# A change to a kernel

A Trainium2 kernel in Tile for eight cores. Each change is traced through the code before it is run; then its result is given, and at the end why.

## The inputs

From the reference program:

~~~python
D_MODEL = 1024
BATCH = 1
SEQ = 256
DEPTH = 2
N_MIXERS = 2
N_SUB = 3
EPS = 1e-6
HG_KDIM = 128
HG_HEADS = D_MODEL // HG_KDIM
HG_VDIM = D_MODEL // HG_HEADS
HG_F = HG_HEADS * HG_KDIM
HG_CHUNK = 64
GM_FFN = 6 * D_MODEL
GM_HALF = GM_FFN // 2
GM_GROUPS = 8
GM_GDIM = GM_HALF // GM_GROUPS
GM_CHUNK = 128
D_FF = ((8 * D_MODEL // 3 + 127) // 128) * 128
N_HGRN = (DEPTH + 1) // 2
N_GMLP = DEPTH // 2
kernel_name = "hybrid_hgrn2_gmlp_macaron_adaln"
_drawn_inputs = setup_float32
def setup_float32(seed: int = 0) -> dict:
    key = jax.random.key(0)
    ks = jax.random.split(key, 24)
    f32 = jnp.float32
    def nrm(k, shape, s):
        return s * jax.random.normal(k, shape, f32)
    return {
        "x": nrm(ks[0], (BATCH, SEQ, D_MODEL), 1.0),
        "c": nrm(ks[1], (BATCH, D_MODEL), 1.0),
        "ada_w": nrm(ks[2], (DEPTH, D_MODEL, 3 * N_SUB * D_MODEL), 0.5 * D_MODEL ** -0.5),
        "ada_b": nrm(ks[3], (DEPTH, 3 * N_SUB * D_MODEL), 0.02),
        "norm_pre": 1.0 + nrm(ks[4], (DEPTH, N_SUB, D_MODEL), 0.02),
        "norm_post": 1.0 + nrm(ks[5], (DEPTH, N_SUB, D_MODEL), 0.02),
        "ffn_w_in": nrm(ks[6], (DEPTH, 2, D_MODEL, 2 * D_FF), D_MODEL ** -0.5),
        "ffn_w_out": nrm(ks[7], (DEPTH, 2, D_FF, D_MODEL), D_FF ** -0.5),
        "hg_w_in": nrm(ks[8], (N_HGRN, D_MODEL, 2 * HG_F + 2 * D_MODEL), D_MODEL ** -0.5),
        "hg_w_out": nrm(ks[9], (N_HGRN, D_MODEL, D_MODEL), D_MODEL ** -0.5),
        "hg_out_norm": 1.0 + nrm(ks[10], (N_HGRN, HG_VDIM), 0.02),
        "hg_lb": nrm(ks[11], (DEPTH + 1, HG_F), 0.1),
        "gm_w_in": nrm(ks[12], (N_GMLP, D_MODEL, GM_FFN), D_MODEL ** -0.5),
        "gm_b_in": nrm(ks[13], (N_GMLP, GM_FFN), 0.02),
        "gm_ln_g": 1.0 + nrm(ks[14], (N_GMLP, GM_HALF), 0.02),
        "gm_ln_b": nrm(ks[15], (N_GMLP, GM_HALF), 0.02),
        "gm_w_s": nrm(ks[16], (N_GMLP, GM_GROUPS, GM_CHUNK, GM_CHUNK), GM_CHUNK ** -0.5),
        "gm_b_s": 1.0 + nrm(ks[17], (N_GMLP, GM_GROUPS, GM_CHUNK), 0.02),
        "gm_w_out": nrm(ks[18], (N_GMLP, GM_HALF, D_MODEL), GM_HALF ** -0.5),
    }
def setup_float32(seed=0):
    import zlib
    import numpy as np
    out = dict(_drawn_inputs(seed))
    spreads = {}
    factors = {'norm_pre': 4.254,
     'norm_post': 5.616,
     'hg_out_norm': 7.929,
     'hg_lb': 8.0,
     'gm_b_in': 8.0,
     'gm_ln_g': 8.0,
     'gm_ln_b': 8.0,
     'gm_b_s': 8.0}
    for name, (base, spread) in spreads.items():
        noise = np.random.default_rng([zlib.crc32(name.encode()), seed]).standard_normal(out[name].shape)
        drawn = base * np.exp(spread * noise) if base else spread * noise
        out[name] = __import__('jax').numpy.asarray(drawn.astype(out[name].dtype))
    for name, factor in factors.items():
        out[name] = (out[name] * factor).astype(out[name].dtype)
    return out
def setup_inputs():
    return {k: jnp.asarray(v).astype(jnp.bfloat16) for k, v in setup_float32(0).items()}
~~~

## The kernel

This version passes the check below.

~~~python
import ml_dtypes
import numpy as np
import concourse.bass as bass
from concourse import mybir
BF = mybir.dt.bfloat16
F32 = mybir.dt.float32
I32 = mybir.dt.int32
ACTF = mybir.ActivationFunctionType
OP = mybir.AluOpType
AX = mybir.AxisListType
ALL = ("core_a", "core_b", "hbm")
EPS = 1e-6
RSQRT_MAGIC = float(0x5F3759DF)
NCH = 8
FF = 352
KT = (128, 128, 96)
GC = 384
BIG = 2.0 ** 62
WINDOW = 3
FREE = 14
def input_shard_spec():
    return {
        "c": (None, ALL),
        "ada_w": (None, ALL, None),
        "ffn_w_out": (None, None, ALL, None),
        "hg_w_out": (None, ALL, None),
        "hg_lb": (None, ALL),
        "gm_ln_g": (None, ALL),
        "gm_ln_b": (None, ALL),
        "gm_w_s": (None, ALL, None, None),
        "gm_b_s": (None, ALL, None),
        "gm_w_out": (None, ALL, None),
    }
def _tables():
    n = 128
    t = np.arange(n)[None, :]
    s = np.arange(n)[:, None]
    G = np.zeros((n, 9, n), np.float32)
    M = np.zeros((n, 8, n), np.float32)
    for l in range(7):
        L = 2 << l
        same = (t // L) == (s // L)
        mid = (t // L) * L + L // 2
        right = t >= mid
        G[:, l] = np.where(right, (s >= mid) & (s <= t), (s > t) & (s < mid)) & same
        M[:, l] = same & right & (s < mid)
    G[:, 7] = s > t
    G[:, 8] = s <= t
    M[:, 7] = s == t
    ident = np.eye(n, dtype=np.float32)
    tri = (s <= t).astype(np.float32)
    stat = (t // 8 == s // 8) / 1024.0
    tab = np.concatenate([ident, tri, stat, G.reshape(n, -1), M.reshape(n, -1)], axis=1)
    return tab.astype(ml_dtypes.bfloat16)
def kernel(tc, ins, outs):
    nc = tc.nc
    x, out = ins["x"], outs[0]
    pid = nc.sync.partition_id()
    tab_d = nc.inline_tensor(_tables(), name="tables")
    E = mybir.EngineType
    pe, act, dve, pool, sp = nc.tensor, nc.scalar, nc.vector, nc.gpsimd, nc.sync
    with (
        tc.sbuf_pool(name="cst", bufs=1) as cp,
        tc.sbuf_pool(name="wts", bufs=1) as wp,
        tc.sbuf_pool(name="xch", bufs=1) as xp,
        tc.sbuf_pool(name="wk", bufs=2) as wk,
        tc.psum_pool(name="ps", bufs=1) as pp,
    ):
        a2a = [[xp.tile([128, 8, 128], BF, name=f"a2a{s}{h}") for h in range(2)] for s in range(6)]
        agb = [[xp.tile([128, 8, NCH, 16], BF, name=f"ag{s}{h}") for h in range(2)] for s in range(6)]
        modb = [xp.tile([128, 8, 24], F32, name=f"mod{i}") for i in range(6)]
        ag0 = [xp.tile([128, 8, NCH, 16], BF, name=f"agx{h}") for h in range(2)]
        lnst = [xp.tile([128, 8, 3], F32, name=f"lnst{h}") for h in range(2)]
        shared = [t[:] for p in a2a for t in p] + [t[:] for p in agb for t in p]
        shared += [t[:] for t in modb + ag0 + lnst]
        with (
            tc.collective(replica_groups=[list(range(8))], shared_outs=shared, sems=34) as cc,
            tc.manual_schedule(engines={E.PE, E.Activation, E.DVE, E.Pool, E.SP}),
        ):
            sems = list(cc.sems)
            last = [None]
            def mm(*a, **k):
                last[0] = pe.matmul(*a, **k)
            def tr(*a, **k):
                last[0] = pe.transpose(*a, **k)
            def send(dst, src, **pat):
                sem = sems.pop()
                inc = cc.remote_dma_broadcast_einops(dst, src, remote_sem=sem, **pat)
                cc.wait_inc(sem, inc, acquire=[dst])
            flow = []
            queue = []
            def bulk(dst, src):
                if lazy[0]:
                    queue.append((dst, src))
                    return
                d = sp.dma_start(out=dst, in_=src)
                if len(flow) >= WINDOW and len(flow) > FREE:
                    tc.add_manual_dep(d.ins, flow[-WINDOW].ins.name, mybir.DependencyInfo(
                        mybir.DependencyClass.Sync, mybir.DependencyReason.DATA), reason="load window")
                if gate[0] is not None:
                    tc.add_manual_dep(d.ins, gate[0].ins.name, mybir.DependencyInfo(
                        mybir.DependencyClass.Sync, mybir.DependencyReason.DATA), reason="queue order")
                    gate[0] = None
                flow.append(d)
            lazy = [False]
            gate = [None]
            def pump(n):
                for dst, src in queue[:n]:
                    d = sp.dma_start(out=dst, in_=src)
                    tc.add_manual_dep(d.ins, last[0].ins.name, mybir.DependencyInfo(
                        mybir.DependencyClass.Sync, mybir.DependencyReason.DATA), reason="load pace")
                del queue[:n]
            ada = {}
            def load_ada(i, eng=None):
                ada[i] = wp.tile([128, 3072], BF, name=f"ada{i}", tag="ada", bufs=3)
                src = ins["ada_w"][i // 3, :, (i % 3) * 3072:(i % 3 + 1) * 3072]
                if eng is not None:
                    eng.dma_start(out=ada[i][:], in_=src)
                else:
                    for k in range(4):
                        bulk(ada[i][:, k * 768:(k + 1) * 768], src[:, k * 768:(k + 1) * 768])
            load_ada(0, act)
            c_sb = cp.tile([128, 1], BF, name="c_sb")
            sp.dma_start(out=c_sb[:], in_=ins["c"][0].rearrange("(p o) -> p o", o=1))
            tab = cp.tile([128, 384 + 17 * 128], BF, name="tab")
            sp.dma_start(out=tab[:, 0:384], in_=tab_d[:, 0:384])
            xo = cp.tile([128, 2, 128], BF, name="xo")
            for h in range(2):
                sp.dma_start(out=xo[:, h, :], in_=x[0, bass.ds(pid * 16 + h * 128, 16), :].rearrange("t (c d) -> (t c) d", d=128))
            prm = cp.tile([96, 128], BF, name="prm")
            sp.dma_start(out=prm[0:48, :], in_=ins["norm_pre"].rearrange("l s (c d) -> (l s c) d", d=128))
            sp.dma_start(out=prm[48:96, :], in_=ins["norm_post"].rearrange("l s (c d) -> (l s c) d", d=128))
            adab = [cp.tile([72, 128], BF, name=f"adab{l}") for l in range(2)]
            sp.dma_start(out=adab[0][:], in_=ins["ada_b"][0].rearrange("(c d) -> c d", d=128))
            lbn = cp.tile([128, 3, 128], BF, name="lbn")
            sp.dma_start(out=lbn[:], in_=ins["hg_lb"].rearrange("(o a) b -> o a b", o=1).broadcast_to([128, 3, 128]))
            w_in = {}
            w_out = {}
            def load_ffn(i):
                l, j = i // 2, i % 2
                wi = wp.tile([128, NCH, 2, FF], BF, name=f"wi{i}", tag="wi", bufs=2)
                for q in range(4 if i == 0 else 0):
                    a, k = q // 2, q % 2 * 4
                    bulk(wi[:, k:k + 4, a, :], ins["ffn_w_in"][l, j, k * 128:(k + 4) * 128, a * 8 * FF:(a + 1) * 8 * FF]
                         .rearrange("(k p) e -> p k e", p=128)[:, :, bass.ds(pid * FF, FF)])
                for k in range(NCH if i > 0 else 0):
                    bulk(wi[:, k], ins["ffn_w_in"][l, j, k * 128:(k + 1) * 128, :]
                         .rearrange("p (a e) -> p a e", a=2)[:, :, bass.ds(pid * FF, FF)])
                w_in[i] = wi
                if i > 0:
                    load_out(i)
            def load_out(i):
                l, j = i // 2, i % 2
                wo = wp.tile([128, 3, 1024], BF, name=f"wo{i}", tag="wo", bufs=2)
                for k in range(3):
                    for q in range(2):
                        bulk(wo[0:KT[k], k, q * 512:(q + 1) * 512], ins["ffn_w_out"][l, j, k * 128:k * 128 + KT[k], q * 512:(q + 1) * 512])
                w_out[i] = wo
            load_ffn(0)
            ident = tab[:, 0:128]
            tri = tab[:, 128:256]
            Gt = tab[:, 384:384 + 9 * 128]
            Mt = tab[:, 384 + 9 * 128:384 + 17 * 128].rearrange("p (l t) -> p l t", t=128)
            onesV = cp.tile([128, 128], BF, name="onesV")
            dve.memset(onesV[:], 1.0 / 128)
            ones1 = cp.tile([128, 128], BF, name="ones1")
            dve.memset(ones1[:], 1.0)
            epsc = cp.tile([128, 1], F32, name="epsc")
            dve.memset(epsc[:], EPS)
            nhalf = cp.tile([128, 1], F32, name="nhalf")
            dve.memset(nhalf[:], -0.5)
            def act_tables(name):
                act.preload_act_table_set(name)
            SILU, LN_EXP, GELU = "silu_and_others", "natural_log_exp_and_others", "gelu_apprx_tanh_and_others"
            identf = cp.tile([128, 128], F32, name="identf")
            statf = cp.tile([128, 128], F32, name="statf")
            act_tables(LN_EXP)
            ce = cp.tile([128, 1], F32, name="ce")
            act.activation(ce[:], c_sb[:], ACTF.Exp, scale=-1.0)
            dve.tensor_scalar(ce[:], ce[:], 1.0, None, OP.add)
            dve.reciprocal(ce[:], ce[:])
            cond = cp.tile([128, 1], BF, name="cond")
            dve.tensor_tensor(cond[:], ce[:], c_sb[:], OP.mult)
            dve.tensor_copy(statf[:], tab[:, 256:384])
            dve.tensor_copy(identf[:], ident)
            def warm(dst, n):
                for _ in range(n):
                    mm(dst, ident, ident, start=True, stop=True)
            def idle(q, n):
                warm(pp.tile([128, 128], F32, name="ps_w", tag=f"y{q}")[:], n)
            def ada_mm(i):
                ps = pp.tile([128, 24], F32, name="ps_ada", tag="st")
                for j in range(24):
                    mm(ps[:, j:j + 1], ada[i][:, j * 128:(j + 1) * 128], cond[:], start=True, stop=True)
                sb = wk.tile([128, 24], F32, name="ada_sb")
                act.copy(sb[:], ps[:])
                send(modb[i][:], sb[:], repeat="R p f -> S p R f")
            def rows_to_cols(src, rows, name, tag="st"):
                ps = pp.tile([128, rows], BF, name="ps_rt", tag=tag)
                tr(ps[:], src, tab[0:rows, 0:rows])
                sb = cp.tile([128, rows], F32, name=name)
                dve.tensor_copy(sb[:], ps[:])
                return sb
            coefs = {}
            def mods_dve(i):
                eng = dve if i == 0 else pool
                red = wk.tile([128, 24], F32, name="mods_r")
                dve.tensor_reduce(red[:], modb[i][:].rearrange("p r j -> p j r"), AX.X, OP.add)
                m = cp.tile([128, 24], F32, name=f"mods{i}")
                eng.tensor_tensor(m[:], red[:], adabT[i // 3][:, (i % 3) * 24:(i % 3 + 1) * 24], OP.add)
                ac = wk.tile([128, 2, NCH], F32, name="ac")
                eng.tensor_scalar(m[:, 8:16], m[:, 8:16], 1.0, None, OP.add)
                eng.tensor_tensor(ac[:, 0, :], m[:, 8:16], prmT[:, i * 8:i * 8 + 8], OP.mult)
                eng.tensor_tensor(ac[:, 1, :], m[:, 16:24], prmT[:, 48 + i * 8:56 + i * 8], OP.mult)
                coefs[i] = [ac, m[:, 0:8]]
            def mods_bc(i):
                ac = coefs[i][0]
                acb = wk.tile([128, 2, 16, NCH], F32, name="acb", tag="acb", bufs=1)
                src = ac[:].unsqueeze(2).broadcast_to([128, 2, 16, NCH])
                if i == 1:
                    act.copy(acb[:], src)
                else:
                    pool.tensor_copy(acb[:], src)
                coefs[i].append(acb)
            def mods_pe(i):
                acb = coefs[i][2]
                ps = pp.tile([128, 2, 128], F32, name="ps_ac", tag="st")
                for j in range(2):
                    mm(ps[:, j, :], acb[:, j].rearrange("p t c -> p (t c)"), identf[:], start=True, stop=True)
                tb = wk.tile([128, 2, 128], F32, name="act")
                act.copy(tb[:], ps[:])
                coefs[i] = (tb[:, 0, :], coefs[i][1], tb[:, 1, :])
            def bc_ch(ap):
                return ap.unsqueeze(2).broadcast_to([128, NCH, 16])
            def row_sq(src, ss):
                jk = wk.tile([128, 128], BF, name="c_sq")
                act.activation(jk[:], src, ACTF.Square, accum_out=ss)
            def tok_mean(ss, n, name):
                ps = pp.tile([128, n], F32, name="ps_st", tag="st")
                mm(ps[:], statf[:], ss, start=True, stop=True)
                return ps
            def rsqrt(v, name):
                y = wk.tile([128, 1], F32, name=name)
                pool.tensor_tensor(y[:], v, nhalf[:], OP.pow)
                return y
            h_now = {}
            def publish(s, h, hb):
                buf = agb[s][h] if s >= 0 else ag0[h]
                send(buf[:], hb, repeat="R p c t -> S p R c t")
                h_now[h] = lambda ch: buf[:, :, ch, :]
            def contig(s, h, hc):
                dve.tensor_copy(hc[:].rearrange("p c (r t) -> p r c t", t=16), agb[s][h][:])
            adabT = [None, None]
            xres = [cp.tile([128, 128], F32, name=f"xres{h}") for h in range(2)]
            ss0 = [wk.tile([128, 1], F32, name="c_s0") for h in range(2)]
            for h in range(2):
                row_sq(xo[:, h, :], ss0[h][:])
            ada_mm(0)
            vsq = [[cp.tile([128, 1], F32, name=f"vsq{h}{q}") for q in range(2)] for h in range(2)]
            r0 = []
            for h in range(2):
                ps = pp.tile([128, 1], F32, name="ps_r0", tag=f"o{h}")
                mm(ps[:], statf[:], ss0[h][:], start=True, stop=True)
                dve.tensor_scalar(vsq[h][0][:], ps[:], EPS, None, OP.add)
                r0.append(rsqrt(vsq[h][0][:], "r0"))
            prmT = rows_to_cols(prm[:], 96, "prmT")
            adabT[0] = rows_to_cols(adab[0][:], 72, "adabT0")
            half = prmT[:, 48:96].rearrange("p (l s c) -> p l s c", l=2, s=3)
            for j in (0, 2):
                dve.tensor_scalar(half[:, :, j, :], half[:, :, j, :], 0.5, None, OP.mult)
            xr, pt0 = [], []
            for h in range(2):
                xr.append(wk.tile([128, 128], BF, name="c_hs"))
                act.activation(xr[h][:], xo[:, h, :], ACTF.Copy, scale=r0[h][:])
                pt0.append(pp.tile([128, 128], F32, name="ps_pt", tag=f"y{h}"))
                mm(pt0[h][:], xr[h][:], ident, start=True, stop=True)
            hg_keep = {}
            mods_dve(0)
            for h in range(2):
                pt = pt0[h][:].rearrange("p (t c) -> p c t", t=16)
                ha = wk.tile([128, NCH, 16], F32, name="c_xa")
                dve.tensor_tensor(ha[:], pt, bc_ch(coefs[0][0][:, 0, :]), OP.mult)
                hb = wk.tile([128, NCH, 16], BF, name="c_hb")
                gate[0] = dve.tensor_tensor(hb[:], ha[:], bc_ch(coefs[0][1]), OP.add)
                publish(-1, h, hb[:])
            load_out(0)
            sp.dma_start(out=adab[1][:], in_=ins["ada_b"][1].rearrange("(c d) -> c d", d=128))
            onm = cp.tile([128, 1], BF, name="onm")
            sp.dma_start(out=onm[:], in_=ins["hg_out_norm"][0].rearrange("(p o) -> p o", o=1))
            load_ada(1)
            hwi = wp.tile([128, NCH, 4, 128], BF, name="hwi")
            for k in range(NCH):
                bulk(hwi[:, k], ins["hg_w_in"][0, k * 128:(k + 1) * 128, :]
                     .rearrange("p (f e) -> p f e", f=4)[:, :, bass.ds(pid * 128, 128)])
            for q in range(2):
                n = 17 * 64
                bulk(tab[:, 384 + q * n:384 + (q + 1) * n], tab_d[:, 384 + q * n:384 + (q + 1) * n])
            hwo = wp.tile([128, 1024], BF, name="hwo")
            bulk(hwo[:], ins["hg_w_out"][0])
            gbu = cp.tile([3, 128], BF, name="gbu")
            sp.dma_start(out=gbu[:], in_=ins["gm_b_in"][0, bass.ds(pid * GC, GC)].rearrange("(a b) -> a b", b=128))
            gbv = cp.tile([1, GC], BF, name="gbv")
            sp.dma_start(out=gbv[:], in_=ins["gm_b_in"][:, bass.ds(pid * GC + 8 * GC, GC)])
            glg = cp.tile([128, GC], BF, name="glg")
            sp.dma_start(out=glg[:], in_=ins["gm_ln_g"].broadcast_to([128, GC]))
            glb = cp.tile([1, GC], BF, name="glb")
            sp.dma_start(out=glb[:], in_=ins["gm_ln_b"][:, :])
            gws = cp.tile([128, 128], BF, name="gws")
            sp.dma_start(out=gws[:], in_=ins["gm_w_s"][0, 0])
            gbs = cp.tile([1, 128], BF, name="gbs")
            sp.dma_start(out=gbs[:], in_=ins["gm_b_s"][0])
            lazy[0] = True
            load_ada(2)
            load_ffn(1)
            load_ada(3)
            load_ffn(2)
            load_ada(4)
            gwi = wp.tile([128, NCH, 2, GC], BF, name="gwi")
            for k in range(NCH):
                bulk(gwi[:, k], ins["gm_w_in"][0, k * 128:(k + 1) * 128, :]
                     .rearrange("p (a e) -> p a e", a=2)[:, :, bass.ds(pid * GC, GC)])
            gwo = wp.tile([128, 3, 1024], BF, name="gwo")
            for k in range(3):
                for q in range(2):
                    bulk(gwo[:, k, q * 512:(q + 1) * 512], ins["gm_w_out"][0, k * 128:(k + 1) * 128, q * 512:(q + 1) * 512])
            load_ada(5)
            load_ffn(3)
            lb_max = cp.tile([128, 128], F32, name="lb_mx")
            dve.tensor_tensor(lb_max[:], lbn[:, 0, :], lbn[:, 1, :], OP.max)
            dve.tensor_tensor(lb_max[:], lb_max[:], lbn[:, 2, :], OP.max)
            lb_e = cp.tile([128, 3, 128], F32, name="lb_e")
            dve.tensor_tensor(lb_e[:], lbn[:], lb_max[:].unsqueeze(1).broadcast_to([128, 3, 128]), OP.subtract)
            act.activation(lb_e[:], lb_e[:], ACTF.Exp)
            hg_keep["e"] = lb_e
            act_tables(SILU)
            mods_bc(0)
            for h in range(2):
                dve.tensor_copy(xres[h][:], xo[:, h, :])
            evac = [None]
            def emit_out(s, h, lhs, rhs, parts):
                po = [pp.tile([128, 4, 128], F32, name="ps_o", tag=f"o{b}") for b in range(2)]
                src = wk.tile([128, 8, 16, NCH], BF, name="a2a_src")
                n = len(parts)
                def unit(kt):
                    for b in range(2):
                        for d in range(4):
                            mm(po[b][:, d, :], lhs(kt, b * 4 + d), rhs(kt), start=(kt == 0 and d == 0), stop=(kt == n - 1 and d == 3), skip_group_check=True)
                        if kt < n - 1:
                            continue
                        o_v = po[b][:].rearrange("p c (s t) -> p s t c", t=16)
                        s_v = src[:, :, :, b * 4:b * 4 + 4]
                        if b == 0:
                            dve.tensor_copy(s_v, o_v)
                        else:
                            evac[0] = act.copy(s_v, o_v)
                    if kt == n - 1:
                        send(a2a[s][h][:], src[:].rearrange("p s t c -> p s (t c)"), rearrange="R p S f -> S p R f")
                return [lambda kt=kt: unit(kt) for kt in range(n)]
            def ffn_units(i, s, h):
                hid = [wk.tile([128, 128], BF, name=f"hid{j}") for j in range(3)]
                pab = [None] * 3
                def w_unit(j, ab):
                    n = KT[j]
                    if ab == 0:
                        pab[j] = pp.tile([128, 2, 128], F32, name="ps_ab", tag=f"ab{j}")
                    p = pab[j]
                    if j == 0 and ab == 0:
                        warm(p[:, 0, :], 26 if s == 0 and h == 0 else 4)
                    for k in range(NCH):
                        mm(p[0:n, ab, :], w_in[i][:, k, ab, j * 128:j * 128 + n], h_now[h](k), start=(k == 0), stop=(k == NCH - 1))
                def post(j):
                    n, p = KT[j], pab[j]
                    e = wk.tile([128, 128], F32, name="f_e")
                    act.activation(e[0:n, :], p[0:n, 0, :], ACTF.Silu)
                    dve.tensor_tensor(hid[j][0:n, :], e[0:n, :], p[0:n, 1, :], OP.mult)
                o = emit_out(s, h, lambda kt, ch: w_out[i][0:KT[kt], kt, ch * 128:(ch + 1) * 128],
                             lambda kt: hid[kt][0:KT[kt], :], KT)
                u = {f"{'ab'[ab]}{j}": (lambda j=j, ab=ab: w_unit(j, ab)) for j in range(3) for ab in range(2)}
                u.update({f"p{j}": (lambda j=j: post(j)) for j in range(3)})
                u.update({f"w{j}": o[j] for j in range(3)})
                return u
            def hg_setup_b():
                e = hg_keep["e"]
                sm = cp.tile([128, 128], F32, name="lb_s")
                dve.tensor_tensor(sm[:], e[:, 0, :], e[:, 1, :], OP.add)
                dve.tensor_tensor(sm[:], sm[:], e[:, 2, :], OP.add)
                dve.reciprocal(sm[:], sm[:])
                lb = cp.tile([128, 128], F32, name="lb_n")
                dve.tensor_tensor(lb[:], e[:, 0, :], sm[:], OP.mult)
                oml = cp.tile([128, 128], F32, name="oml_n")
                dve.tensor_scalar(oml[:], lb[:], -1.0, 1.0, OP.mult, OP.add)
                lbh = cp.tile([128, 128], BF, name="lb_h")
                dve.tensor_copy(lbh[:], oml[:])
                lbl = cp.tile([128, 128], BF, name="lb_l")
                dve.tensor_tensor(lbl[:], oml[:], lbh[:], OP.subtract)
                hg_keep["hl"] = (lb, lbh, lbl)
            def hg_setup_c():
                lb, lbh, lbl = hg_keep["hl"]
                ps = pp.tile([128, 128], F32, name="ps_lb", tag="st")
                mm(ps[:, 0:1], lbh[:], ident[:, 0:1], start=True, stop=False)
                mm(ps[:, 0:1], lbl[:], ident[:, 0:1], start=False, stop=True)
                omt = cp.tile([128, 1], F32, name="omt")
                dve.tensor_copy(omt[:], ps[:, 0:1])
                onf = cp.tile([128, 1], F32, name="onf")
                dve.tensor_copy(onf[:], onm[:])
                hg_keep["c"] = (lb, omt, onf)
                adabT[1] = rows_to_cols(adab[1][:], 72, "adabT1", "y1")
            def hg_units(s, h):
                lb, omt, onf = hg_keep["c"]
                t = {}
                hv = h_now[h]
                def u_hc():
                    t["hc"] = wk.tile([128, NCH, 128], BF, name="h_contig")
                    contig(s - 1, h, t["hc"])
                def u_nat():
                    pfi = pp.tile([128, 2, 128], F32, name="ps_fi", tag="ab0")
                    for k in range(NCH):
                        mm(pfi[:], t["hc"][:, k, :], hwi[:, k, 1:3, :], start=(k == 0), stop=(k == NCH - 1))
                    e = wk.tile([128, 128], F32, name="hg_e", tag="b6")
                    act.activation(e[:], pfi[:, 0, :], ACTF.Exp, scale=-1.0)
                    dve.tensor_scalar(e[:], e[:], BIG, None, OP.min)
                    r = wk.tile([128, 128], F32, name="hg_r", tag="b7")
                    dve.tensor_tensor(r[:], e[:], lb[:], OP.mult)
                    ln1 = wk.tile([128, 128], F32, name="hg_ln1", tag="f_e")
                    act.activation(ln1[:], e[:], ACTF.Ln, bias=1.0)
                    act.activation(r[:], r[:], ACTF.Ln, bias=1.0)
                    t.update(r=r, ln1=ln1, pfi=pfi)
                def u_nat2():
                    r, ln1, pfi = t["r"], t["ln1"], t["pfi"]
                    ln = wk.tile([128, 128], F32, name="hg_ln")
                    dve.tensor_tensor(ln[:], r[:], ln1[:], OP.subtract)
                    hi = wk.tile([128, 128], BF, name="hg_hi")
                    dve.tensor_copy(hi[:], ln[:])
                    lo = wk.tile([128, 128], BF, name="hg_lo")
                    dve.tensor_tensor(lo[:], ln[:], hi[:], OP.subtract)
                    t.update(hi=hi, lo=lo)
                def u_v():
                    v = cp.tile([128, 128], BF, name=f"hg_v{h}")
                    act.copy(v[:], t["pfi"][:, 1, :])
                    t["v"] = v
                def u_tr(j):
                    if j == 0:
                        t["pq"] = pp.tile([128, 3, 128], F32, name="ps_qfg", tag="ab1")
                        t["e3"] = wk.tile([128, 3, 128], F32, name="hg_e3", tag="b3")
                        warm(t["pq"][:, 0, :], 8 if h == 0 else 0)
                    pq = t["pq"]
                    col = (0, 1, 3)[j]
                    for k in range(NCH):
                        mm(pq[:, j, :], hwi[:, k, col, :], hv(k), start=(k == 0), stop=(k == NCH - 1))
                def u_ex():
                    pq, e = t["pq"], t["e3"]
                    act.activation(e[:, 0:3:2, :], pq[:, 0:3:2, :], ACTF.Exp, scale=-1.0)
                    act.activation(e[:, 1, :], pq[:, 1, :], ACTF.Exp)
                def u_r3(a, b):
                    e = t["e3"][:, a:b, :]
                    dve.tensor_scalar(e, e, BIG, None, OP.min)
                    if a == 0:
                        t["r3"] = wk.tile([128, 3, 128], F32, name="hg_r3", tag="b5")
                    r = t["r3"][:, a:b, :]
                    act.activation(r, e, ACTF.Ln, bias=1.0)
                    act.activation(r, r, ACTF.Exp, scale=-1.0)
                def u_arg():
                    pa = [pp.tile([128, 4, 128], F32, name="ps_arg", tag=f"o{b}") for b in range(2)]
                    for b in range(2):
                        for q, w in enumerate((t["hi"], t["lo"])):
                            if b == 0:
                                mm(pa[0][:], w[:], Gt[:, 0:512], start=(q == 0), stop=(q == 1))
                            else:
                                mm(pa[1][:, 0:3, :], w[:], Gt[:, 512:896], start=(q == 0), stop=False, skip_group_check=True)
                                mm(pa[1][:, 3, :], w[:], Gt[:, (7 + h) * 128:(8 + h) * 128], start=False, stop=(q == 1), skip_group_check=True)
                    t["pa"] = pa
                def u_E(b):
                    if b == 0:
                        t["E"] = wk.tile([128, 8, 128], BF, name="hg_E", tag="b0")
                    act.activation(t["E"][:, b * 4:b * 4 + 4, :], t["pa"][b][:], ACTF.Exp)
                def u_qkg():
                    r, pq = t["r3"], t["pq"]
                    kq = wk.tile([128, 2, 128], BF, name="hg_kq")
                    dve.tensor_scalar(kq[:, 0, :], r[:, 1, :], omt[:, 0:1], None, OP.mult)
                    dve.tensor_tensor(kq[:, 1, :], r[:, 0, :], pq[:, 0, :], OP.mult)
                    t.update(kq=kq, kT=kq[:, 0, :], qT=kq[:, 1, :])
                def u_g():
                    r, pq = t["r3"], t["pq"]
                    gT = wk.tile([128, 128], F32, name="hg_gT")
                    dve.scalar_tensor_tensor(gT[:], pq[:, 2, :], onf[:], r[:, 2, :], OP.mult, OP.mult)
                    t["gT"] = gT
                def u_x(b):
                    Ex = t["E"]
                    if b == 0:
                        t["x"] = wk.tile([128, 2, 8, 128], BF, name="hg_x", tag="b1")
                        t["kx"], t["qx"] = t["x"][:, 0], t["x"][:, 1]
                        if h == 0:
                            hg_keep["kx"], hg_keep["v"] = t["kx"], t["v"]
                    sl = slice(b * 4, b * 4 + 4)
                    dve.tensor_tensor(t["x"][:, :, sl, :], Ex[:, sl, :].unsqueeze(1).broadcast_to([128, 2, 4, 128]),
                                      t["kq"][:].unsqueeze(2).broadcast_to([128, 2, 4, 128]), OP.mult)
                def u_sc(b):
                    if b == 0:
                        t["P"] = wk.tile([128, 8, 128], BF, name="hg_P", tag="b2")
                    kx, qx = t["kx"], t["qx"]
                    psc = pp.tile([128, 4, 128], F32, name="ps_sc", tag=f"o{b}")
                    for j in range(4):
                        l = b * 4 + j
                        if l < 7:
                            mm(psc[:, j, :], kx[:, l, :], qx[:, l, :], start=True, stop=True)
                        else:
                            mm(psc[:, j, :], t["kT"], t["qT"], start=True, stop=True)
                    t[f"psc{b}"] = psc
                    if b == 1 and h == 1:
                        pcx = pp.tile([128, 128], F32, name="ps_cx", tag="ab2")
                        mm(pcx[:], hg_keep["kx"][:, 7, :], qx[:, 7, :], start=True, stop=True)
                        Px = wk.tile([128, 128], BF, name="hg_Px")
                        act.copy(Px[:], pcx[:])
                        t["Px"] = Px
                def u_P(b):
                    dve.tensor_tensor(t["P"][:, b * 4:b * 4 + 4, :], t[f"psc{b}"][:], Mt[:, b * 4:b * 4 + 4, :], OP.mult)
                def u_ho():
                    P = t["P"]
                    po = pp.tile([128, 128], F32, name="ps_ho", tag="ab2")
                    if h == 1:
                        mm(po[:], hg_keep["v"][:], t["Px"][:], start=True, stop=False)
                    for l in range(8):
                        mm(po[:], t["v"][:], P[:, l, :], start=(l == 0 and h == 0), stop=(l == 7))
                    osq = wk.tile([128, 128], BF, name="hg_osq")
                    act.activation(osq[:], po[:], ACTF.Square)
                    og = wk.tile([128, 128], F32, name="hg_og", tag="b7")
                    dve.tensor_tensor(og[:], t["gT"][:], po[:], OP.mult)
                    t.update(osq=osq, og=og)
                def u_hn():
                    osq, og = t["osq"], t["og"]
                    pst = pp.tile([128, 128], F32, name="ps_hst", tag="ab2")
                    mm(pst[:], onesV[:], osq[:], start=True, stop=True)
                    lr = wk.tile([128, 128], F32, name="hg_lr", tag="b6")
                    act.activation(lr[:], pst[:], ACTF.Ln, bias=epsc[:])
                    act.activation(lr[:], lr[:], ACTF.Exp, scale=-0.5)
                    oh = wk.tile([128, 128], BF, name="hg_oh")
                    dve.tensor_tensor(oh[:], og[:], lr[:], OP.mult)
                    t["oh"] = oh
                u = dict(hc=u_hc, nat=u_nat, nat2=u_nat2, v=u_v, ex=u_ex, r3=lambda: u_r3(0, 3), E0=lambda: u_E(0), E1=lambda: u_E(1), x0=lambda: u_x(0), x1=lambda: u_x(1), gt=u_g, q=lambda: u_tr(0), g=lambda: u_tr(2), f=lambda: u_tr(1), arg=u_arg, qkg=u_qkg,
                         P0=lambda: u_P(0), P1=lambda: u_P(1), sc0=lambda: u_sc(0), sc1=lambda: u_sc(1), ho=u_ho, hn=u_hn)
                (u["out"],) = emit_out(
                    s, h, lambda kt, ch: hwo[:, ch * 128:(ch + 1) * 128], lambda kt: t["oh"][:], (128,))
                return u
            gm = {}
            def gm_setup(i):
                if i == 0:
                    gm["bu"] = rows_to_cols(gbu[:], 3, "gm_bu", "y0")
                    ps = pp.tile([128, 128], BF, name="ps_wsT", tag="st")
                    tr(ps[:], gws[:], ident)
                    wsT = cp.tile([128, 128], BF, name="wsT")
                    dve.tensor_tensor(wsT[:], tri, ps[:], OP.mult)
                    gm["wsT"] = wsT
                    return
                ps2 = pp.tile([1, 128], F32, name="ps_wsum", tag="y1")
                mm(ps2[:], ones1[:, 0:1], gm["wsT"][:], start=True, stop=True)
                wsr = cp.tile([1, 128], F32, name="wsr")
                dve.tensor_copy(wsr[:], ps2[:])
                wsh = cp.tile([1, 128], BF, name="wsh")
                dve.tensor_copy(wsh[:], wsr[:])
                wsl = cp.tile([1, 128], BF, name="wsl")
                dve.tensor_tensor(wsl[:], wsr[:], wsh[:], OP.subtract)
                gm["rows"] = (wsh, wsl)
            def gm_units(s, h):
                t = {}
                hv = h_now[h]
                def u_hc():
                    t["hc"] = wk.tile([128, NCH, 128], BF, name="h_contig")
                    contig(s - 1, h, t["hc"])
                def u_v():
                    pv = pp.tile([128, GC], F32, name="ps_v", tag="ab0")
                    for k in range(NCH):
                        mm(pv[:], t["hc"][:, k, :], gwi[:, k, 1, :], start=(k == 0), stop=False)
                    mm(pv[:], ones1[0:1, :], gbv[:], start=False, stop=True)
                    t["pv"] = pv
                def u_vg():
                    pv = t["pv"]
                    vg = wk.tile([128, GC], BF, name="gm_vg", tag="b0")
                    act.activation(vg[:], pv[:], ACTF.Gelu_apprx_tanh)
                    st = wk.tile([128, 6], F32, name="gm_bn")
                    dve.bn_stats(st[:], vg[:])
                    mv = wk.tile([128, 2], F32, name="gm_mv")
                    dve.bn_aggr(mv[:], st[:])
                    tp = wk.tile([128, 3], F32, name="gm_tp")
                    dve.memset(tp[:, 0:1], float(GC))
                    dve.tensor_copy(tp[:, 1:2], mv[:, 0:1])
                    dve.tensor_scalar(tp[:, 2:3], mv[:, 1:2], float(GC), None, OP.mult)
                    send(lnst[h][:], tp[:], repeat="R p f -> S p R f")
                    t["vg"] = vg
                def u_u(j):
                    if j == 0:
                        t["pu"] = pp.tile([128, 3, 128], F32, name="ps_u", tag="ab1")
                        t["uT"] = wk.tile([128, 3, 128], BF, name="gm_uT", tag="b3")
                        if h == 0:
                            warm(t["pu"][:, 0, :], 8)
                    pu, uT = t["pu"], t["uT"]
                    for k in range(NCH):
                        mm(pu[:, j, :], gwi[:, k, 0, j * 128:(j + 1) * 128], hv(k), start=(k == 0), stop=(k == NCH - 1))
                def u_ug():
                    for j in range(3):
                        act.activation(t["uT"][:, j, :], t["pu"][:, j, :], ACTF.Gelu_apprx_tanh, bias=gm["bu"][:, j:j + 1])
                def u_b():
                    wsh, wsl = gm["rows"]
                    t["psp"] = pp.tile([128, 3, 128], F32, name="ps_sp", tag="ab2")
                    for j in range(3):
                        gl = glb[:, j * 128:(j + 1) * 128]
                        mm(t["psp"][:, j, :], gl, wsh[:], start=(j == 0), stop=False, skip_group_check=True)
                        mm(t["psp"][:, j, :], gl, wsl[:], start=False, stop=False, skip_group_check=True)
                        mm(t["psp"][:, j, :], ones1[0:1, :], gbs[:], start=False, stop=False, skip_group_check=True)
                def u_ln():
                    mv = wk.tile([128, 2], F32, name="gm_mv2")
                    dve.bn_aggr(mv[:], lnst[h][:].rearrange("p r f -> p (r f)"))
                    dve.tensor_scalar(mv[:, 1:2], mv[:, 1:2], EPS, None, OP.add)
                    rs = rsqrt(mv[:, 1:2], "gmr")[:]
                    t.update(mv=mv, rs=rs)
                def u_vh():
                    mv = t["mv"]
                    vh = wk.tile([128, GC], BF, name="gm_vh", tag="b5")
                    dve.scalar_tensor_tensor(vh[:], t["vg"][:], mv[:, 0:1], glg[:], OP.subtract, OP.mult)
                    t["vh"] = vh
                def u_wr():
                    wr = wk.tile([128, 128], BF, name="gm_wr")
                    dve.tensor_scalar(wr[:], gm["wsT"][:], t["rs"], None, OP.mult)
                    t["wr"] = wr
                def u_sp():
                    hid = [wk.tile([128, 128], BF, name=f"hid{j}") for j in range(3)]
                    for j in range(3):
                        mm(t["psp"][:, j, :], t["vh"][:, j * 128:(j + 1) * 128], t["wr"][:], start=False, stop=True, skip_group_check=True)
                    t["hid"] = hid
                def u_sh(j):
                        dve.tensor_tensor(t["hid"][j][:], t["uT"][:, j, :], t["psp"][:, j, :], OP.mult)
                u = dict(hc=u_hc, v=u_v, vg=u_vg, ug=u_ug, u0=lambda: u_u(0), u1=lambda: u_u(1), u2=lambda: u_u(2), b=u_b, ln=u_ln, vh=u_vh, wr=u_wr, sp=u_sp, sh0=lambda: u_sh(0), sh1=lambda: u_sh(1), sh2=lambda: u_sh(2))
                o = emit_out(s, h, lambda kt, ch: gwo[:, kt, ch * 128:(ch + 1) * 128], lambda kt: t["hid"][kt][:], (128,) * 3)
                u.update(o0=o[0], o1=o[1], o2=o[2])
                return u
            xb = [cp.tile([128, 128], BF, name=f"xb{h}") for h in range(2)]
            def chain_segs(s, h):
                t = {}
                C = coefs[s][2]
                v_old, v_new = vsq[h][s % 2], vsq[h][(s + 1) % 2]
                def c_y():
                    py = pp.tile([128, 128], F32, name="ps_y", tag=f"y{h}")
                    for r in range(8):
                        mm(py[:], a2a[s][h][:, r, :], ident, start=(r == 0), stop=(r == 7))
                    ss = wk.tile([128, 3], F32, name="c_ss")
                    row_sq(py[:], ss[:, 0:1])
                    t.update(ss=ss, py=py)
                def c_d():
                    ss, py = t["ss"], t["py"]
                    yc = wk.tile([128, 128], F32, name="c_yc")
                    dve.tensor_tensor(yc[:], C, py[:], OP.mult)
                    if s < 5:
                        jk = wk.tile([128, 128], F32, name="c_jk")
                        dve.tensor_tensor_reduce(jk[:], xres[h][:], yc[:], 2.0, 0.0, OP.mult, OP.add, ss[:, 1:2])
                        if (s, h) in ((0, 1), (1, 0)):
                            j2 = wk.tile([128, 128], F32, name="c_jk")
                            dve.tensor_tensor_reduce(j2[:], yc[:], yc[:], 1.0, 0.0, OP.mult, OP.add, ss[:, 2:3])
                        else:
                            row_sq(yc[:], ss[:, 2:3])
                    t["yc"] = yc
                def c_s():
                    ss = t["ss"]
                    ps = tok_mean(ss[:, 0:1], 1, "rp")
                    v = wk.tile([128, 1], F32, name="rpv")
                    dve.tensor_scalar(v[:], ps[:], EPS, None, OP.add)
                    t["r"] = rsqrt(v[:], "rp")
                    if s < 5:
                        q = wk.tile([128, 1], F32, name="c_q")
                        dve.reciprocal(q[:], v[:])
                        t["q"] = q
                def c_m():
                    r = t["r"][:]
                    if s == 5:
                        xb = wk.tile([128, 128], BF, name="c_xb")
                        evac[0] = dve.scalar_tensor_tensor(xb[:], t["yc"][:], r, xres[h][:], OP.mult, OP.add)
                        send(agb[s][h][:].rearrange("p r c t -> p r (c t)"), xb[:], repeat="R p f -> S p R f")
                        return
                    ps = tok_mean(t["ss"][:, 1:3], 2, "rq")
                    w = wk.tile([128, 1], F32, name="c_w")
                    dve.scalar_tensor_tensor(w[:], ps[:, 1:2], t["q"][:], v_old[:], OP.mult, OP.add)
                    dve.scalar_tensor_tensor(v_new[:], ps[:, 0:1], r, w[:], OP.mult, OP.add)
                    t["rq"] = rsqrt(v_new[:], "rq")
                def c_x():
                    dve.scalar_tensor_tensor(xres[h][:], t["yc"][:], t["r"][:], xres[h][:], OP.mult, OP.add)
                    xa = wk.tile([128, 128], F32, name="c_xa")
                    dve.tensor_tensor(xa[:], xres[h][:], coefs[s + 1][0], OP.mult)
                    t["xa"] = xa
                def c_h():
                    hs = wk.tile([128, 128], BF, name="c_hs")
                    dve.tensor_scalar(hs[:], t["xa"][:], t["rq"][:], None, OP.mult)
                    t["hs"] = hs
                def c_t():
                    pt = pp.tile([128, 128], F32, name="ps_pt", tag=f"y{h}")
                    mm(pt[:], t["hs"][:], ident, start=True, stop=True)
                    hb = wk.tile([128, NCH, 16], BF, name="c_hb")
                    dve.tensor_tensor(hb[:], pt[:].rearrange("p (t c) -> p c t", t=16), bc_ch(coefs[s + 1][1]), OP.add)
                    publish(s, h, hb[:])
                return dict(Y=c_y, D=c_d, S=c_s, M=c_m, W=c_x, H=c_h, T=c_t)
            def final(h):
                src = agb[5][h][:].rearrange("p r c t -> p r (c t)")
                dst = out[0, h * 128:(h + 1) * 128, :].rearrange("(r t) (c d) -> (t c) r d", t=16, d=128)
                d = sp.dma_start(out=dst, in_=src)
                if h == 0:
                    tc.add_manual_dep(d.ins, evac[0].ins.name, mybir.DependencyInfo(
                        mybir.DependencyClass.Sync, mybir.DependencyReason.DATA), reason="queue order")
            def run(order, *dicts, **fns):
                table = {}
                for d in dicts:
                    table.update(d)
                table.update(fns)
                for n in order.split():
                    if n.isdigit():
                        pump(int(n))
                    elif n[0] == "K":
                        idle(int(n[1]), int(n[2:]))
                    elif n in table:
                        table[n]()
            def pre(p, d):
                return {p + k: v for k, v in d.items()}
            def mods_fns(i):
                return dict(AD=lambda: ada_mm(i), MD=lambda: mods_dve(i), MB=lambda: mods_bc(i), MP=lambda: mods_pe(i))
            def ffn(i, s, c, orders, **fns):
                for h in range(2):
                    run(orders[h], ffn_units(i, s, h), c, fns)
                    c = chain_segs(s, h)
                return c
            PLAIN = ("a0 4 b0 p0 Y 3 a1 D S b1 M W H a2 b2 p1 p2 w0 T MD MB {0} w1 w2",
                     "MP a0 4 b0 p0 Y 3 a1 D S b1 M W H a2 b2 p1 p2 w0 T {1} w1 w2 AD")
            def plain(g0="", g1=""):
                return [o.format(g0, g1) for o in PLAIN]
            c = ffn(0, 0, {}, ("a0 a1 a2 LB b0 p0 b1 p1 b2 p2 LC MP0 w0 w1 w2 AD",
                               "a0 b0 p0 Y a1 D S MD MB b1 M MP W H a2 b2 p1 p2 w0 T w1 w2"),
                    MP0=lambda: mods_pe(0), LB=hg_setup_b, LC=hg_setup_c, **mods_fns(1))
            act_tables(LN_EXP)
            u = hg_units(1, 0)
            run("q hc nat 5 g f Y ex 5 nat2 r3 S arg K010 D M K028 E0 qkg E1 v x0 W x1 sc0 K016 H T P0 sc1 K010 P1 gt", u, c, mods_fns(2))
            w = hg_units(1, 1)
            run("5 2hc 1ho 2q 1hn 2nat 1out 2g 2f 2ex 2nat2 AD 2arg 4 2r3", pre("1", u), pre("2", w), mods_fns(2))
            c = chain_segs(1, 0)
            f0 = ffn_units(1, 2, 0)
            run("Y K108 MD 2E0 2qkg 2E1 D MB S K112 2x0 M MP 5 2v W H 2sc0 K110 2x1 T K108 2P0 2sc1 K106 2P1 2gt 2ho K112 2hn Fa0 Fb0 2out 4", pre("2", w), pre("F", f0), c, mods_fns(2))
            act_tables(SILU)
            c = chain_segs(1, 1)
            def both(i):
                f, g = mods_fns(i + 1), mods_fns(i + 2)
                return dict(f, AD=g["AD"])
            o = plain("G0", "G1")
            f = dict(G0=lambda: gm_setup(0), G1=lambda: gm_setup(1), A3=mods_fns(3)["AD"], **both(2))
            run("7 A3 a1 p0 b1 p1 Y 3 a2 D S b2 M p2 W H w0 w1 w2 T MD MB G0 K020", f0, c, f)
            c = chain_segs(2, 0)
            run(o[1], ffn_units(1, 2, 1), c, f)
            c = chain_segs(2, 1)
            c = ffn(2, 3, c, plain(), **both(3))
            act_tables(GELU)
            u = gm_units(4, 0)
            run("u0 4 hc v vg Y u1 S D 4 u2 ug ln vh M b K008 wr W sp K012 sh0 H sh1 T K004 sh2 MD MB", u, c, mods_fns(5))
            w = gm_units(4, 1)
            run("1o0 1o1 1o2 2u0 2hc MP 2v 4 2vg 2u1", pre("1", u), pre("2", w), mods_fns(5))
            c = chain_segs(4, 0)
            run("Y D S 2u2 2ug 2ln 2vh M 2b K114 2wr W 2sp K112 2sh0 H 2sh1 T K104 2sh2 2o0 2o1 2o2", pre("2", w), c, mods_fns(5))
            act_tables(SILU)
            c = chain_segs(4, 1)
            pump(99)
            c = ffn(3, 5, c, ("a0 b0 p0 Y a1 D S b1 M W H a2 b2 p1 p2 w0 T w1 w2", "a0 b0 p0 a1 b1 p1 a2 b2 p2 w0 w1 w2 Y D S K012 M"))
            run("Y D S M", c)
            final(0)
            final(1)
~~~

## The check

Each version is built for the chip and then run in the instruction-level simulator with its race detector on. The run must end, and the outputs must be finite and agree with the reference within bounds. A version can fail by a data race, a semaphore race, a deadlock, NaN or inf, wrong values, a read of memory that it has not written, or a refusal by the build. The simulator fills memory that was never written with NaN and refuses most reads of bytes that still belong to an earlier tile. Tile gives a tile its slot at its first write; tiles of one tag take their slots in the order in which the code first writes them, while other ready work may be reordered; a deadlock over slots is found when the kernel is built.

## Change 1, to the kernel above

~~~diff
--- before.py
+++ after.py
@@ -134,6 +134,7 @@
             sp.dma_start(out=adab[0][:], in_=ins["ada_b"][0].rearrange("(c d) -> c d", d=128))
             lbn = cp.tile([128, 3, 128], BF, name="lbn")
             sp.dma_start(out=lbn[:], in_=ins["hg_lb"].rearrange("(o a) b -> o a b", o=1).broadcast_to([128, 3, 128]))
+            held = []
             w_in = {}
             w_out = {}
             def load_ffn(i):
@@ -141,8 +142,8 @@
                 wi = wp.tile([128, NCH, 2, FF], BF, name=f"wi{i}", tag="wi", bufs=2)
                 for q in range(4 if i == 0 else 0):
                     a, k = q // 2, q % 2 * 4
-                    bulk(wi[:, k:k + 4, a, :], ins["ffn_w_in"][l, j, k * 128:(k + 4) * 128, a * 8 * FF:(a + 1) * 8 * FF]
-                         .rearrange("(k p) e -> p k e", p=128)[:, :, bass.ds(pid * FF, FF)])
+                    (held.append if q == 3 else lambda p: bulk(*p))((wi[:, k:k + 4, a, :], ins["ffn_w_in"][l, j, k * 128:(k + 4) * 128, a * 8 * FF:(a + 1) * 8 * FF]
+                         .rearrange("(k p) e -> p k e", p=128)[:, :, bass.ds(pid * FF, FF)]))
                 for k in range(NCH if i > 0 else 0):
                     bulk(wi[:, k], ins["ffn_w_in"][l, j, k * 128:(k + 1) * 128, :]
                          .rearrange("p (a e) -> p a e", a=2)[:, :, bass.ds(pid * FF, FF)])
@@ -224,7 +225,7 @@
                 coefs[i].append(acb)
             def mods_pe(i):
                 acb = coefs[i][2]
-                ps = pp.tile([128, 2, 128], F32, name="ps_ac", tag="st")
+                ps = pp.tile([128, 2, 128], F32, name="ps_ac", tag="y1" if i else "st")
                 for j in range(2):
                     mm(ps[:, j, :], acb[:, j].rearrange("p t c -> p (t c)"), identf[:], start=True, stop=True)
                 tb = wk.tile([128, 2, 128], F32, name="act")
@@ -283,6 +284,8 @@
                 hb = wk.tile([128, NCH, 16], BF, name="c_hb")
                 gate[0] = dve.tensor_tensor(hb[:], ha[:], bc_ch(coefs[0][1]), OP.add)
                 publish(-1, h, hb[:])
+                if h == 0:
+                    bulk(*held[0])
             load_out(0)
             sp.dma_start(out=adab[1][:], in_=ins["ada_b"][1].rearrange("(c d) -> c d", d=128))
             onm = cp.tile([128, 1], BF, name="onm")
@@ -296,7 +299,6 @@
                 n = 17 * 64
                 bulk(tab[:, 384 + q * n:384 + (q + 1) * n], tab_d[:, 384 + q * n:384 + (q + 1) * n])
             hwo = wp.tile([128, 1024], BF, name="hwo")
-            bulk(hwo[:], ins["hg_w_out"][0])
             gbu = cp.tile([3, 128], BF, name="gbu")
             sp.dma_start(out=gbu[:], in_=ins["gm_b_in"][0, bass.ds(pid * GC, GC)].rearrange("(a b) -> a b", b=128))
             gbv = cp.tile([1, GC], BF, name="gbv")
@@ -310,6 +312,7 @@
             gbs = cp.tile([1, 128], BF, name="gbs")
             sp.dma_start(out=gbs[:], in_=ins["gm_b_s"][0])
             lazy[0] = True
+            bulk(hwo[:], ins["hg_w_out"][0])
             load_ada(2)
             load_ffn(1)
             load_ada(3)
@@ -396,7 +399,7 @@
                 hg_keep["hl"] = (lb, lbh, lbl)
             def hg_setup_c():
                 lb, lbh, lbl = hg_keep["hl"]
-                ps = pp.tile([128, 128], F32, name="ps_lb", tag="st")
+                ps = pp.tile([128, 128], F32, name="ps_lb", tag="y0")
                 mm(ps[:, 0:1], lbh[:], ident[:, 0:1], start=True, stop=False)
                 mm(ps[:, 0:1], lbl[:], ident[:, 0:1], start=False, stop=True)
                 omt = cp.tile([128, 1], F32, name="omt")
@@ -727,17 +730,17 @@
                      "MP a0 4 b0 p0 Y 3 a1 D S b1 M W H a2 b2 p1 p2 w0 T {1} w1 w2 AD")
             def plain(g0="", g1=""):
                 return [o.format(g0, g1) for o in PLAIN]
-            c = ffn(0, 0, {}, ("a0 a1 a2 LB b0 p0 b1 p1 b2 p2 LC MP0 w0 w1 w2 AD",
-                               "a0 b0 p0 Y a1 D S MD MB b1 M MP W H a2 b2 p1 p2 w0 T w1 w2"),
+            c = ffn(0, 0, {}, ("a0 a1 a2 MP0 LB b0 p0 b1 p1 b2 p2 LC w0 w1 w2",
+                               "a0 AD b0 p0 Y a1 D S MD MB b1 M MP W H a2 b2 p1 p2 w0 T w1 w2"),
                     MP0=lambda: mods_pe(0), LB=hg_setup_b, LC=hg_setup_c, **mods_fns(1))
             act_tables(LN_EXP)
             u = hg_units(1, 0)
-            run("q hc nat 5 g f Y ex 5 nat2 r3 S arg K010 D M K028 E0 qkg E1 v x0 W x1 sc0 K016 H T P0 sc1 K010 P1 gt", u, c, mods_fns(2))
+            run("q hc nat 6 g f Y ex 5 nat2 r3 S arg K010 D M K028 E0 qkg E1 v x0 W x1 sc0 K016 H T P0 sc1 K010 P1 gt", u, c, mods_fns(2))
             w = hg_units(1, 1)
-            run("5 2hc 1ho 2q 1hn 2nat 1out 2g 2f 2ex 2nat2 AD 2arg 4 2r3", pre("1", u), pre("2", w), mods_fns(2))
+            run("7 2hc 1ho 2q 1hn 2nat 1out 2g 2f 2ex 2nat2 AD 2arg 4 2r3", pre("1", u), pre("2", w), mods_fns(2))
             c = chain_segs(1, 0)
             f0 = ffn_units(1, 2, 0)
-            run("Y K108 MD 2E0 2qkg 2E1 D MB S K112 2x0 M MP 5 2v W H 2sc0 K110 2x1 T K108 2P0 2sc1 K106 2P1 2gt 2ho K112 2hn Fa0 Fb0 2out 4", pre("2", w), pre("F", f0), c, mods_fns(2))
+            run("Y K108 MD 2E0 2qkg 2E1 D MB S K112 2x0 M MP 2v W H 2sc0 K110 2x1 T K108 2P0 2sc1 6 K106 2P1 2gt 2ho K112 2hn Fa0 Fb0 2out", pre("2", w), pre("F", f0), c, mods_fns(2))
             act_tables(SILU)
             c = chain_segs(1, 1)
             def both(i):
@@ -745,7 +748,7 @@
                 return dict(f, AD=g["AD"])
             o = plain("G0", "G1")
             f = dict(G0=lambda: gm_setup(0), G1=lambda: gm_setup(1), A3=mods_fns(3)["AD"], **both(2))
-            run("7 A3 a1 p0 b1 p1 Y 3 a2 D S b2 M p2 W H w0 w1 w2 T MD MB G0 K020", f0, c, f)
+            run("5 A3 a1 p0 b1 p1 Y 3 a2 D S b2 M p2 W H w0 w1 T w2 MD MB G0 K020", f0, c, f)
             c = chain_segs(2, 0)
             run(o[1], ffn_units(1, 2, 1), c, f)
             c = chain_segs(2, 1)
~~~

### Trace

1. The hunks in the diff's order.
 - `held = []`; the q == 3 quarter of `wi0` (a=1, k 4..7) is kept in `held` instead of going to `bulk`.
 - `mods_pe`: PSUM tag `y1` for i > 0, `st` for i = 0.
 - `bulk(*held[0])` is issued after `publish(-1, 0, ...)`.
 - `bulk(hwo...)` moves from before `lazy[0] = True` to after it, so it becomes the first entry of `queue`.
 - `hg_setup_c`: `ps_lb` moves from `st` to `y0`.
 - First FFN orders: `MP0` earlier, `AD` moves from the h=0 order to the h=1 order.
 - Pump counts: run 1 `5 5` to `6 5`; run 2 `5 4` to `7 4`; run 3 `5 4` to a single `6`; the `f0` run `7 3` to `5 3`, with `T` before `w2`.

2. Does the held quarter reach SBUF before its read? The lambda calls `bulk` for q = 0..2, and `held[0]` is the pair for q = 3. It is issued in the publish loop at h = 0. Its first reader is unit `b0` of the first FFN, for k = 4..7, later in the code. `gate[0]` is then the h = 0 `hb` write; the h = 1 gate passes to the first DMA of `load_out(0)`. That `hb` write needs `modb[0]`, `xo` and `adab[0]`, all produced by instructions issued earlier, so the gate makes no cycle. `wi0` is written under its own name before `b0`. Closed.

3. Can tag `y1` for `mods_pe(i > 0)` lock or collide? In the first FFN, `MP` follows the `y1` tile of `rows_to_cols(adab[1]...)`, which a DVE copy drains. In the third hyena-free run (the order beginning `Y K108`), the chain is (1,0) on `y0`; `MP` takes `y1` after `K112` and is read by `act.copy` before `K110`. In `PLAIN[1]`, `MP` comes first, after the preceding chain's `T` on `y1`, whose reader, the `hb` add, is already written. In the gm phase `MP` follows chain (3,1), whose `T` is past. Every earlier `y1` tile has its last reader written before the next tile's first write, so slots turn over.

4. `ps_lb` on `y0`: the previous tile is `pt0[0]`, read by the `ha` multiply; the next is chain (0,0)'s `py`. `omt` copies it out in between. The two matmuls form one group with `start=True` on the first. Nothing open here.

5. `MP0` and `AD` moved. `MP0` needs `coefs[0][2]` from `mods_bc(0)`, which is called before the first FFN. `chain_segs(0, 0)` reads `coefs[0][2]` after the h=0 run, when the tuple is set. `AD` (i = 1) now follows `a0` of h=1 and precedes `MD`, `MB`, `MP`, `W`. On `st` its tile is drained by `act.copy` before `S` takes the tag. The number of `send` calls is unchanged, and each still pops its own semaphore in the same order on every core.

6. The new queue. Entries: `hwo` 1; `ada2` 2–5; `ffn1` 6–19 (8 for `wi`, 6 for `wo`); `ada3` 20–23; `ffn2` 24–37; `ada4` 38–41; `gwi` 42–49; `gwo` 50–55; `ada5` 56–59; `ffn3` 60–73. Before the change, without `hwo`, `ada5` was 55–58.

7. Running pump totals after the change:
 - run 1: 6, 11; run 2: 18, 22; run 3: 28;
 - `f0` run: 33, 36; `o[1]` run: 40, 43;
 - `ffn(2, 3, ...)`: h=0 47, 50; h=1 54, 57;
 - gm runs: 61, 65, 69; then `pump(99)`.
 Before the change: 5, 10, 15, 19, 24, 28, 35, 38, 42, 45, 49, 52, 56, 59, and so on. The old total at the end of `ffn(2, 3)` was 59.

8. Does each reader find its entries? `1out` needs entry 1: 6 are out. `AD` for i = 2 needs 5: 18. `Fa0` needs 13: 22 or more. `A3` needs 23: 33. `AD` for i = 4 closes `o[1]` and needs 41: 43, enough. `wi2` and `wo2` need 37: 43.

9. Which `AD` ends `ffn(2, 3)`? `both(3)` gives `AD=g["AD"]` with `g = mods_fns(5)`, so `PLAIN[1]` ends in `ada_mm(5)`. It needs entries 56–59, but the total at that point is 57. The three runs pumped 6+5+7+4+6 = 28, as before, but the `f0` run gives 8 where it gave 10, and `hwo` added one entry. The old margin was 59 − 58 = 1; the new one is 57 − 59 = −2.

10. What does `ada_mm(5)` then read? `load_ada` splits the tile as `ada[i][:, k * 768:(k + 1) * 768]`. Entries 56 and 57 are quarters 0 and 1, columns 0–1535. The loop `for j in range(24)` reads `ada[i][:, j * 128:(j + 1) * 128]`, so j = 0..11 are written, while j = 12..23 read columns 1536–3071, which no earlier line wrote. Entries 58 and 59 come out only with the first `4` of the gm run, after this read in program order, so Tile cannot order them before it. Tag `ada` has `bufs=3`: `ada5` takes the slot `ada2` had, so those bytes still belong to `ada2`. The final `pump(99)` comes too late as well.

11. Remaining places. `gwi` (49) and `gwo` (55) are out by the gm units, and `ffn3` comes by `pump(99)`. Moving `T` before `w2` swaps PE work on `y1` and on `o0`/`o1`; `h_now[1]` is first used later. No second fault appears.

12. Weighing: the tag moves, the held load and the reordered `AD` hold up. The short pump count is fixed by program order, on every schedule: the j = 12..23 matmuls of `ada_mm(5)` read half a tile not yet loaded. The expected first failure is the refusal of that read, before any wrong value could be compared.

Verdict before the run: it reads memory that it has not written, or goes out of bounds (chance of passing: 3 in 100).

### Result

The version read memory that it had not written, or went out of bounds.

~~~text
concourse.bass_interp.WorkerFailure: Worker process crashed during simulation: 1 (exit code 1), 2 (exit code 1), 3 (exit code 1), 4 (exit code 1), 5 (exit code 1), 6 (exit code 1), 7 (exit code 1), 8 (exit code 1)
Worker 1 raised RuntimeError: Attempt to read data for sbuf tensor ada5_328 (id: 101) accessed memory that's potentially conflicting with
- ada2_319 (line 115, id: 92)
(The other workers' errors are in this exception's `raised`, and on stderr.)
~~~

## Why change 1 failed

Another version passed the same check. Against the failing version:

~~~diff
--- before.py
+++ after.py
@@ -748,9 +748,9 @@
                 return dict(f, AD=g["AD"])
             o = plain("G0", "G1")
             f = dict(G0=lambda: gm_setup(0), G1=lambda: gm_setup(1), A3=mods_fns(3)["AD"], **both(2))
-            run("5 A3 a1 p0 b1 p1 Y 3 a2 D S b2 M p2 W H w0 w1 T w2 MD MB G0 K020", f0, c, f)
+            run("6 A3 a1 p0 b1 p1 Y 3 a2 D S b2 M p2 W H w0 w1 T w2 MD MB G0 K020", f0, c, f)
             c = chain_segs(2, 0)
-            run(o[1], ffn_units(1, 2, 1), c, f)
+            run(o[1].replace("a0 4", "a0 6"), ffn_units(1, 2, 1), c, f)
             c = chain_segs(2, 1)
             c = ffn(2, 3, c, plain(), **both(3))
             act_tables(GELU)
~~~

The code decides this by counting. Loads made after `lazy[0] = True` wait in `queue` until an order token or the final `pump(99)` pumps them. Moving `bulk(hwo[:], ...)` behind that line made it entry 1 and shifted `load_ada(5)` from entries 55–58 to 56–59. The `f0` run also dropped from `7 A3` to `5 A3`. By the `AD` closing `ffn(2, 3, ...)`, the pumps total 28 + 8 + 7 + 14 = 57, against 59 before.

That `AD` is `ada_mm(5)`. Entries 56 and 57 fill columns 0–1535 of `ada5`; entries 58 and 59 come with the next run's first `4`. The loop's j = 12..23 therefore read bytes nothing had written under that name. Tag `ada` has three slots, and the message names the previous owner, `ada2`. Likely j = 12 is refused first; the message names no matmul.

The repair's two lines add 1 and 2, giving 60 against 59. The `replace("a0 4", "a0 6")` alone would reach 59; `6 A3` alone stops at 58 (neither run). It is a cure: the loads now precede the read.

A chip would be harmed (not run): the late quarters are issued after the matmuls in program order, so half of the modulation would come from `ada2`'s weights.

The trace in hindsight. The forecast was right. Steps 9 and 10 decided it: 57 pumped against 59 needed, with columns 1536–3071 unwritten; the message confirms the `ada2` slot that step 10 named. Step 8 is false in one count, which does not affect the result. "6 are out" at `1out`: that unit follows the `7`, so 6 + 5 + 7 = 18 are out. `w0` of `f0`, which step 8 leaves out, follows `5` and `3`, so 36 are out, and it reads only `wo[:, 0, :]`, entries 14 and 15, so it needs 15. Both stay above what is needed. Step 3's label "hyena-free" names nothing in this code: the run beginning `Y K108` is the third of the runs that carry `hg_units`. What the step says of its tags holds. The passing version keeps the held load and the tag moves, which settles the doubts of steps 2 to 5 for the simulator only.

To carry over. When a load joins a paced queue or pump counts change, recount the cumulative pumps at every reader down to the last, including readers in orders the change leaves alone.
